# A change to a kernel

A Trainium2 kernel in raw Bass. Each change is traced through the code before it is run; then its result is given, and at the end why.

## The inputs

From the reference program:

~~~python
D_MODEL = 1024
BATCH = 1
SEQ = 512
DEPTH = 2
DEC_BATCH = 8
DEC_SEQ = 8
PAST_LEN = 2048
PAGE_SIZE = 128
N_EVEN = (DEPTH + 1) // 2
N_ODD = DEPTH // 2
RMS_EPS = 1e-6
D_A = D_MODEL // 2
POOL_WINDOWS = (2, 4, 8, 16)
POOL_GROUP = D_A // len(POOL_WINDOWS)
POOL_HIST = max(POOL_WINDOWS) - 1
H_B = 4
HD_B = 64
D_B = H_B * 2 * HD_B
Q_BLOCK = 128
D_C = D_MODEL // 2
CONV_W = 3
D_WINDOWS = ((128, 1), (512, 4), (2048, 16))
H_DG = 8
HD_D = 64
D_DG = H_DG * HD_D
D_FF = 4 * D_MODEL
D_IN_AB = D_A + 3 * D_B
D_IN_CD = 3 * D_C + 3 * len(D_WINDOWS) * D_DG
D_MIX_AB = D_A + D_B
D_MIX_CD = D_C + D_DG
kernel_name = "hybrid_pool_diffattn_shortconv_dilated_step"
_drawn_inputs = setup_inputs
def setup_inputs(seed: int = 0) -> dict:
    key = jax.random.key(seed)
    ks = jax.random.split(key, 24)
    f32 = jnp.float32
    n_pages = PAST_LEN // PAGE_SIZE
    n_pool = (DEC_BATCH * n_pages * 5) // 4
    def nrm(k, shape, scale=1.0):
        return jax.random.normal(k, shape, f32) * scale
    page_table = jax.random.permutation(ks[0], n_pool)[:DEC_BATCH * n_pages].reshape(DEC_BATCH, n_pages).astype(jnp.int32)
    d_bufs = [nrm(ks[1 + g], (N_ODD, DEC_BATCH, min(w, PAST_LEN), 2, H_DG, HD_D)) for g, (w, _) in enumerate(D_WINDOWS)]
    return {
        'x_prompt': nrm(ks[4], (BATCH, SEQ, D_MODEL)),
        'x_sample': nrm(ks[5], (DEC_BATCH, DEC_SEQ, D_MODEL)),
        'state_a_pool': nrm(ks[6], (N_EVEN, DEC_BATCH, POOL_HIST, D_A)),
        'cache_b_kv': nrm(ks[7], (N_EVEN, n_pool, PAGE_SIZE, 2, H_B, 2 * HD_B)),
        'state_c_conv': nrm(ks[8], (N_ODD, DEC_BATCH, CONV_W - 1, D_C)),
        'cache_d0_kv': d_bufs[0],
        'cache_d1_kv': d_bufs[1],
        'cache_d2_kv': d_bufs[2],
        'page_table': page_table,
        'norm_mix_g': 1.0 + nrm(ks[9], (DEPTH, D_MODEL), 0.05),
        'norm_mlp_g': 1.0 + nrm(ks[10], (DEPTH, D_MODEL), 0.05),
        'norm_out_g': 1.0 + nrm(ks[11], (D_MODEL,), 0.05),
        'w_in_ab': nrm(ks[12], (N_EVEN, D_MODEL, D_IN_AB), D_MODEL ** -0.5),
        'w_out_ab': nrm(ks[13], (N_EVEN, D_MIX_AB, D_MODEL), D_MIX_AB ** -0.5),
        'a_mix': nrm(ks[14], (N_EVEN, len(POOL_WINDOWS), POOL_GROUP, POOL_GROUP), POOL_GROUP ** -0.5),
        'a_scale': 1.0 + nrm(ks[15], (N_EVEN, D_A), 0.1),
        'b_lam': nrm(ks[16], (N_EVEN, 4, HD_B), 0.1),
        'b_subln_g': 1.0 + nrm(ks[17], (N_EVEN, 2 * HD_B), 0.05),
        'w_in_cd': nrm(ks[18], (N_ODD, D_MODEL, D_IN_CD), D_MODEL ** -0.5),
        'w_out_cd': nrm(ks[19], (N_ODD, D_MIX_CD, D_MODEL), D_MIX_CD ** -0.5),
        'c_conv_w': nrm(ks[20], (N_ODD, CONV_W, D_C), CONV_W ** -0.5),
        'w_up': nrm(ks[21], (DEPTH, D_MODEL, D_FF), D_MODEL ** -0.5),
        'w_down': nrm(ks[22], (DEPTH, D_FF, D_MODEL), D_FF ** -0.5),
    }
def setup_inputs(seed=0):
    import zlib
    import numpy as np
    out = dict(_drawn_inputs(seed))
    spreads = {}
    factors = {}
    for name, (base, spread) in spreads.items():
        noise = np.random.default_rng([zlib.crc32(name.encode()), seed]).standard_normal(out[name].shape)
        drawn = base * np.exp(spread * noise) if base else spread * noise
        out[name] = __import__('jax').numpy.asarray(drawn.astype(out[name].dtype))
    for name, factor in factors.items():
        out[name] = (out[name] * factor).astype(out[name].dtype)
    return out
~~~

## The kernel

This version passes the check below. Parts that the changes do not touch are left out, as marked.

~~~python
from contextlib import ExitStack, contextmanager
import numpy as np
import concourse.bass as bass
from concourse import mybir
F32 = mybir.dt.float32
F32R = mybir.dt.float32r
I32 = mybir.dt.int32
ALU = mybir.AluOpType
ACT = mybir.ActivationFunctionType
AX = mybir.AxisListType
ds = bass.ds
P = 128
D = 1024
KT_N = D // P
SEQ, NB, TS = 512, 8, 8
NS = NB * TS
N = SEQ + NS
NH = N // 2
EPS = 1e-6
# ... lines 20 to 27 left out
T_OC = T_CD + 48
T_M1 = T_OC + 8
T_END = T_M1 + 64
# ... lines 31 to 75 left out
class Tally:
    def __init__(self):
        self.n, self.terms = 0, []
    def add(self, k=1):
# ... lines 80 to 96 left out
def build(nc, a):
    with ExitStack() as ctx:
        sem = lambda name: ctx.enter_context(nc.semaphore(name))
        pp = [ctx.enter_context(nc.psum_tensor(f"pp{i}", [P, 1024], F32)) for i in range(4)]
        bank = [pp[i // 2][:, 512 * (i % 2):512 * (i % 2) + 512] for i in range(8)]
        halves = [pp[i][:, :].rearrange("p (h c) -> p h c", h=2)[:, :, 0:NH] for i in range(4)]
        acc = pp[0:2]
# ... lines 104 to 106 left out
        ctx.enter_context(nc.sbuf_tensor("whole_map", [P, total], F32))
# ... lines 108 to 113 left out
        W_X, W_A, W_B = 0, KT_N * N, 3 * KT_N * N
        W_RAW = W_B + 2 * KT_N * N
        W_W = W_RAW + 4096
        W_PROJ = W_W + 4096
        W_TMP = W_PROJ + 16 * N
        W_CONST = W_TMP + 6 * N
        W_G = W_CONST + NC_
        W_S = W_G + 64
        x = at("x", W_X, KT_N * N)
        a_hi, a_lo = at("a_hi", W_A, KT_N * N, F32R), at("a_lo", W_A + KT_N * N, KT_N * N, F32R)
        b_hi, b_lo = at("b_hi", W_B, KT_N * N, F32R), at("b_lo", W_B + KT_N * N, KT_N * N, F32R)
        xk = tiles(x, 8)
# ... lines 126 to 129 left out
        raw_v = [t[:, :].rearrange("p (k j n) -> p k j n", k=KT_N, j=2) for t in raw]
        whi_v = [t[:, :].rearrange("p (k n) -> p k n", k=KT_N) for t in whi]
        wlo_v = [t[:, :].rearrange("p (k n) -> p k n", k=KT_N) for t in wlo]
        proj = at("proj", W_PROJ, 16 * N)
        pk = tiles(proj, 16)
        rnorm = at("rnorm", W_TMP, N)
        r_h = rnorm[:, :].rearrange("p (h c) -> p h c", h=2)
        zbuf = at("zbuf", W_TMP + N, 2 * N)
        sqbuf = at("sqbuf", W_TMP + 3 * N, 2 * N)
        sqsum = at("sqsum", W_TMP + 5 * N, N)
        dummy = at("dummy", total - 8, 1)
        con = at("con", W_CONST, NC_)
        gains = at("gains", W_G, 64)
        cc = lambda n: con[:, C[n][0]:C[n][0] + C[n][1]]
        ident, ones = cc("ident"), cc("ones")
        G_MIX, G_MLP, G_OUT, G_SCALE, G_CONV, G_SUBLN = 0, 16, 32, 40, 44, 56
        W_AX = W_A + 4 * 2048
        W_BH, W_BL = W_B + 4 * N, W_B + KT_N * N + 4 * N
# ... lines 148 to 150 left out
        x_tok = at("x_tok", W_PROJ, 5 * D)[:, :].rearrange("p (t d) -> p t d", d=D)
# ... lines 152 to 154 left out
        kring0, vring0 = at("kring_l0", W_B, 2048), at("vring_l0", W_B + KT_N * N, 2048)
# ... lines 156 to 188 left out
        pt_s1 = [at(f"pt_s1{i}", W_W + 1024 + 512 * i, 512) for i in range(2)]
        e_sa = [e2, e_l1]
        q_st1 = at("q_st1", W_W + 3072, 384)[:, :].rearrange("p (g i c) -> p g i c", g=3, i=4)
        staged = [[q_st[:, 0:1, :, :], q_st[:, 1:2, :, :]], [q_st, q_st1]]
        kt_sa = [[t[:, :].rearrange("p (i g n) -> p i g n", i=4, g=4) for t in k] for k in (kt_l0, kt_l1)]
        orun1 = at("orun1", W_W + 2048, 1024)
        o_g = [at("o_g0", W_BH, 4 * N), at("o_g1", W_BL, 4 * N), at("o_g2", W_PROJ + 8 * N, 4 * N)]
        nm = [at(f"nm{g}", W_V + 512 * g, 512) for g in range(3)]
# ... lines 197 to 202 stand in the diff
        S_NEG, S_TMP, S_ALPHA, S_SUM, S_RUN, S_REC, S_COMB = 0, 5, 6, 12, 18, 26, 34
        neg1 = stat1[:, 320:416].rearrange("p (g c h) -> p g c h", g=3, c=4)
        sum1 = stat1[:, 416:512].rearrange("p (g c h) -> p g c h", g=3, c=4)
        negp = stat1[:, 512:544].rearrange("p (c h) -> p c h", c=4)
        sump = stat1[:, 544:576].rearrange("p (c h) -> p c h", c=4)
        samp = [at("samp0", W_STAT, 512), at("samp1", W_STAT, 512)]
        s_const, s_x, s_gain, s_lam, s_hist, s_page = (sem(n) for n in
            ("const_loaded", "x_loaded", "gains_loaded", "lam_loaded", "hist_loaded", "pages_loaded"))
        raw_loaded = [sem(f"raw_loaded{i}") for i in range(2)]
        whi_ready, wlo_ready = sem("whi_ready"), sem("wlo_ready")
        tile_done, acc_free = sem("tile_done"), sem("acc_free")
        ahi_ready, a_ready = sem("ahi_ready"), sem("a_ready")
        bhi_ready, b_ready = sem("bhi_ready"), sem("b_ready")
        xsq_ready, sqs_done = sem("xsq_ready"), sem("sqs_done")
        ms_ready, v_ready, sqrt_ready = sem("ms_ready"), sem("v_ready"), sem("sqrt_ready")
        gain_ps, gain_ready, xt_ps, x_ready = sem("gain_ps"), sem("gain_ready"), sem("xt_ps"), sem("x_ready")
        sq_up = sem("sq_up")
        dve_step, pool_step = sem("dve_step"), sem("pool_step")
        lam_e, lam_d = sem("lam_e"), sem("lam_d")
        outs = [sem(f"outs{i}") for i in range(4)]
        tk_ps, tv_ps, tk_done, tv_done = (sem(n) for n in ("tk_ps", "tv_ps", "tk_done", "tv_done"))
        kout = [sem(f"kout{i}") for i in range(2)]
        vout = sem("vout")
        q_scaled, qs_saved = sem("q_scaled"), sem("qs_saved")
        hist_ps, hist_done, rows_ps, rows_done, rows_out = (sem(n) for n in
            ("hist_ps", "hist_done", "rows_ps", "rows_done", "rows_out"))
        pm_ready, mix_ps = sem("pm_ready"), sem("mix_ps")
        p0_s, p0_m, p0_e, p0_a, p0_t, p0_at, p0_pv, p0_o = (sem(f"p0_{n}") for n in
            ("s", "m", "e", "a", "t", "at", "pv", "o"))
        p1_s, p1_m, p1_e, p1_t, p1_pt, p1_pv, p1_o = (sem(f"p1_{n}") for n in
            ("s", "m", "e", "t", "pt", "pv", "o"))
        sub_sq, sub_ms, sub_v, sub_r, sub_t = (sem(f"sub_{n}") for n in ("sq", "ms", "v", "r", "t"))
        SS = []
        for L in range(2):
            SS.append({n: sem(f"sa{L}_{n}") for n in
                       ("k00", "k01", "k10", "k11", "v00", "v01", "v10", "v11", "q", "kt_ps", "kt_a", "kt_d", "s", "neg", "e", "pt_ps", "pt",
                        "o_ps", "o", "fin", "fin_ps", "fin_d")})
# ... lines 240 to 246 stand in the diff
            if g == 1:
                return v.rearrange("p (l r) -> p r l", r=4)[:, c, :]
            return v.rearrange("p (l c r) -> p c r l", c=4, r=4)[:, c, :, :]
        def proj_cols(v, g, c):
            return tok_cols(v, g if g < 2 else 0, c)
        units1, items1 = [[], [], []], []
        for g in range(3):
# ... lines 254 to 273 left out
        SCORES, WEIGHTS, OUTPUT = bank[2], bank[3], bank[6][:, 0:P]
        P0_SCORES, P0_WEIGHTS, P0_OUTPUT = pp[2], bank[7], bank[7][:, 0:P]
# ... lines 276 to 279 left out
        P1_SCORES, P1_WEIGHTS, P1_OUTPUT, CB_BANKS = bank[4], bank[5], bank[7], (bank[4], bank[5], bank[7])
# ... lines 281 to 328 left out
        def _(sp):
# ... lines 330 to 342 left out
            def mlp_weights(L, t0):
                up, down = a["w_up"][L], a["w_down"][L].rearrange("(c k) n -> c k n", c=4)
                with sp.Fori(0, 4) as c:
# ... lines 346 to 348 left out
                    with sp.Fori(0, 2) as i:
                        for s in range(2):
                            sp.wait_ge(wlo_ready, (c * 8 + i * 2 + (t0 // 2 + 4 + s)) * 2 - 2)
                            sp.dma_start(raw_v[s].rearrange("p k j n -> p k (j n)"),
                                         down[ds(c, 1), :, ds(i * 512 + 256 * s, 256)]
# ... lines 354 to 402 left out
            sp.dma_start(x_tok[0:NS, 4, :], a["x_sample"].rearrange("b t d -> (b t) d")).then_inc(s_x, 16)
# ... lines 404 to 418 left out
            sp.dma_start(a["new_pool_sample"][0][:, 7:15, :], e2[0][NS:P, :]).then_inc(rows_out, 16)
# ... lines 420 to 430 left out
            for g, (first, end) in enumerate(((1, 7), (7, 10), (10, 12))):
# ... lines 432 to 434 left out
                if g == 0:
                    sp.wait_ge(rows_done, 2)
                    sp.dma_start(a["new_conv_prompt"][0, 0], e2[0][NS - 2:NS, :]).then_inc(rows_out, 16)
                    for j in range(2):
                        sp.dma_start(a["new_conv_sample"][0][:, j, :], e2[0][NS + 6 + j:P:8, :]).then_inc(rows_out, 16)
# ... lines 440 to 448 left out
            for t in range(5):
                sp.wait_ge(yt_done, t + 1)
                if t < 4:
                    sp.dma_start(a["y_prompt"][0, P * t:P * t + P, :], y_tok[:, t, :]).then_inc(outs[2], 16)
                else:
                    sp.dma_start(a["y_sample"].rearrange("b t d -> (b t) d"), y_tok[0:NS, t, :]).then_inc(outs[2], 16)
# ... lines 455 to 460 left out
        def _(pe):
            def dense(group, n_groups, m_hi, m_lo, ready, ready_base, hook=None, peel=False):
                def four(G, first):
                    for q in range(4):
                        s = q % 2
                        pe.wait_ge(wlo_ready, G * 4 + (q + 1))
                        pe.wait_ge(acc_free, G * 4 + (q + 1))
                        for k in range(KT_N):
                            if first and q == 0:
                                pe.wait_ge(ready, ready_base + (k + 1))
                            for n, (w, m) in enumerate(((whi_v, m_hi), (whi_v, m_lo), (wlo_v, m_hi))):
                                for h in range(2):
                                    last = pe.matmul(acc_h[s][:, h, :], w[s][:, k, :], m[:, k, NH * h:NH * h + NH],
                                                     start=(k == 0 and n == 0), stop=(k == KT_N - 1 and n == 2))
                        last.then_inc(tile_done, 1)
                        if hook and first and q == 0:
                            hook()
                done = 0
                if peel or n_groups == 1:
                    four(group(0), True)
                    done = 1
                if n_groups - done == 1:
                    four(group(done), done == 0)
                elif n_groups > done:
                    with pe.Fori(done, n_groups) as i:
                        four(group(i), done == 0)
            def mean_square(f):
                def go():
                    pe.wait_ge(sqs_done, 8 * (f + 1))
                    for h in range(2):
                        last = pe.matmul(halves[2][:, h, :], ones, sqsum[:, NH * h:NH * h + NH], start=True, stop=True)
                    last.then_inc(ms_ready, 1)
                return go
            def mlp(L, t0):
                G0, fa, fb = t0 // 4, 8 * (1 + 2 * L), (8, 48)[L]
# ... lines 496 to 500 left out
            def token_major(T, kb, g):
                for c in range(5):
                    for kv, (ps, done) in enumerate(((tk_ps, tk_done), (tv_ps, tv_done))):
# ... lines 504 to 506 left out
                        rows = P if c < 4 else NS
# ... lines 508 to 597 left out
            pe.transpose(bank[7][:, 0:57], gain_rows[0:57, :], ident[0:57, 0:57]).then_inc(gain_ps, 1)
            pe.wait_ge(s_x, 32)
            for k in range(KT_N):
                if k >= 2:
                    pe.wait_ge(x_ready, k - 1)
                for t in range(5):
                    rows = P if t < 4 else NS
# ... lines 605 to 614 left out
            pe.wait_ge(acc_free, 2 + T_AB + 4)
            rows_of(0)
            dense(lambda i: i + 1, 3, ahk, alk, a_ready, 0)
            pe.wait_ge(acc_free, 2 + T_AB + 16)
# ... lines 619 to 664 left out
            for h in range(4):
# ... lines 666 to 670 left out
                for f in range(2):
                    last = pe.matmul(halves[1 + h % 2][:, f, :], ones, zbuf[:, N * (h % 2) + NH * f:N * (h % 2) + NH * f + NH],
# ... lines 673 to 678 left out
            dense(lambda i: i + T_CD // 4, 3, ahk, alk, a_ready, 16, hook=mean_square(2), peel=True)
            pe.wait_ge(acc_free, 2 + T_CD + 12)
            pe.wait_ge(s_hist, 48)
            for i in range(4):
                last = pe.transpose(bank[6][:, 16 * i:16 * i + 16], conv_tok[0:16, P * i:P * i + P], ident[0:16, 0:16])
# ... lines 684 to 687 left out
            def group_scores(g, it, bk):
                _, c, par, kc, _ = items1[it]
                for t in range(4):
                    r = 64 * par
                    last = pe.matmul(bk[:, P * t:P * t + P], proj_cols(pk[r:r + 64, t, 0:SEQ], g, c),
                                     proj_cols(pk[r:r + 64, 4 + t, 0:SEQ], g, kc), start=True, stop=True)
                last.then_inc(p1_s, 1)
            def group_weights(it, bk):
                pe.wait_ge(p1_e, it + 1)
                for t in range(4):
                    last = pe.transpose(bk[:, P * t:P * t + P], e2[it % 2][:, P * t:P * t + P], ident)
# ... lines 699 to 708 left out
            for g in range(3):
                dense(lambda i: i + (T_CD // 4 + 3 + 3 * g), 3, ahk, alk, a_ready, 16,
                      hook=conv_rows if g == 0 else None, peel=(g == 0))
                pe.wait_ge(acc_free, 2 + T_CD + 12 * (g + 2))
# ... lines 713 to 719 left out
                for s in range(8 + 2 if g < 2 else 0):
                    if s < 8:
                        for it in units1[g][s][2]:
                            if it >= 4:
                                pe.wait_ge(p1_e, it - 3)
                            group_scores(g, it, bank[it % 4])
                    if 1 <= s <= 8:
                        for it in units1[g][s - 1][2]:
                            if it >= 2:
                                pe.wait_ge(p1_pt, it - 1)
                            group_weights(it, bank[4 + it % 2])
                    if s >= 2:
# ... lines 732 to 737 left out
                        group_product(g, s - 2, bank[6 + u // 2 % 2])
# ... lines 739 to 751 left out
            def statistics(n):
# ... lines 753 to 757 left out
                for g in range(3):
                    for c in range(4):
                        last = pe.transpose(CB_BANKS[g][0:8, P * c:P * c + P], (neg1, sum1)[n][:, g, c, :], ident)
# ... lines 761 to 773 left out
                beside(b, i, 27, factors, 3)
            pe.wait_ge(tk_done, 20)
            pe.wait_ge(tv_done, 20)
            pe.wait_ge(p1_e, units1[2][0][2][0])
            pe.wait_ge(p1_pt, units1[2][0][2][0])
            sample_attention(1, pt_s1, prompt_work)
            pe.wait_ge(cb_u, 4)
            sample_finish(1, orun1, samp[1])
# ... lines 782 to 797 stand in the diff
            def link(ins):
                ins.then_inc(dve_step, 1)
                dve.wait_ge(dve_step, steps.add())
            def split_lo(G, q):
                j = q % 2
                dve.wait_ge(whi_ready, G * 4 + (q + 1))
                dve.tensor_tensor(wlo_v[j], raw_v[q // 2][:, :, j, :], whi_v[j].bitcast(F32),
                                  ALU.subtract).then_inc(wlo_ready, 1)
            def dense(group, n_groups, evac, post=None, peel=False, hook=None, static=False, last=False):
                def four(G, i):
                    for q in range(4):
                        dve.wait_ge(tile_done, G * 4 + (q + 1))
                        if hook and q == 0 and isinstance(i, int) and i == 0:
                            hook()
                        evac(G, i, q)
                        if not (last and q >= 2 and i == n_groups - 1):
                            split_lo(*((G, q + 2) if q < 2 else (G + 1, q - 2)))
                        if post:
                            post(G, i, q)
                done = 0
                while done < n_groups and (static or n_groups - done == 1 or (peel and done == 0)):
                    four(group(done), done)
                    done += 1
                if done < n_groups:
                    with dve.Fori(done, n_groups) as i:
                        four(group(i), i)
            def rms(f):
                def go():
                    dve.wait_ge(ms_ready, f + 1)
                    dve.tensor_scalar(r_h, halves[2], 1.0 / D, EPS, ALU.mult, ALU.add).then_inc(v_ready, 1)
                    dve.wait_ge(sqrt_ready, f + 1)
                    link(dve.reciprocal(rnorm[:, :], rnorm[:, :]))
                return go
            def to_proj(group0=0):
                def evac(G, i, q):
                    dst = proj[:, ds(i * (4 * N) + (4 * group0 + q) * N, N)].rearrange("p (h c) -> p h c", h=2)
                    dve.tensor_tensor(dst, acc_h[q % 2], r_h, ALU.mult).then_inc(acc_free, 1)
                return evac
            def to_proj_streams(group0=0):
                L0 = NH // 16
                def evac(G, i, q):
                    dst = proj[:, ds(i * (4 * N) + (4 * group0 + q) * N, N)]
                    dp = dst[:, 0:SEQ].rearrange("p (r l) -> p r l", r=16)
                    rl = lambda v: v.rearrange("p (l r) -> p r l", r=16)
                    a0, a1 = acc_h[q % 2][:, 0, :], acc_h[q % 2][:, 1, :]
                    dve.tensor_tensor(dp[:, :, 0:L0], rl(a0), rl(rnorm[:, 0:NH]), ALU.mult)
                    dve.tensor_tensor(dp[:, :, L0:32], rl(a1[:, 0:SEQ - NH]), rl(rnorm[:, NH:SEQ]), ALU.mult)
                    dve.tensor_tensor(dst[:, SEQ:N], a1[:, SEQ - NH:NH], rnorm[:, SEQ:N], ALU.mult).then_inc(acc_free, 1)
                return evac
            def up(G, i, q):
                j = q % 2
                z = zbuf[:, N * j:N * j + N]
                dve.tensor_tensor(z.rearrange("p (h c) -> p h c", h=2), acc_h[j], r_h, ALU.mult).then_inc(acc_free, 1)
                dve.wait_ge(acc_free, G * 4 + (q + 3))
                dve.scalar_tensor_tensor(out=sqbuf[:, N * j:N * j + N], in0=z, scalar=0.0, in1=z, op0=ALU.max,
                                         op1=ALU.mult).then_inc(sq_up, 1)
            def up_post(b0):
                def post(G, i, q):
# ... lines 856 to 860 left out
            def down(G, i, q):
                xt = x[:, ds(i * (4 * N) + q * N, N)].rearrange("p (h c) -> p h c", h=2)
                dve.tensor_tensor(xt, xt, acc_h[q % 2], ALU.add).then_inc(acc_free, 1)
            def fin_post(f, gcol):
                def post(G, i, q):
                    k = 4 * i + q
                    dve.wait_ge(ahi_ready, 8 * f + k + 1)
                    dve.scalar_tensor_tensor(out=alk[:, k, :], in0=xk[:, k, :], scalar=gains[:, gcol + k:gcol + k + 1],
# ... lines 869 to 874 stand in the diff
                dense(lambda i: i + (G0 + 2), 2, down)
                with dve.Fori(1, 3) as c:
                    dense(lambda i: c * 4 + (i + G0), 2, up, up_post(c * 8 + fb))
                    dense(lambda i: c * 4 + (i + (G0 + 2)), 2, down)
                dense(lambda i: i + (G0 + 12), 2, up, up_post(24 + fb))
# ... lines 880 to 886 stand in the diff
                    if c == 0 and T:
                        dve.wait_ge(vout, 16 * V_STORES[T - 1])
                    dst, rows = (v_all[:, c, :], P) if c < 4 else (v_s[0:NS, g, :], NS)
                    dve.tensor_copy(dst, bank[6 + c % 2][0:rows, :]).then_inc(tv_done, 1)
            def sample_attention(L, orun, stat, other_work):
                B, S = BLK[L], SS[L]
                neg = lambda i: stat[:, S_NEG + i:S_NEG + i + 1]
                tmp = stat[:, S_TMP:S_TMP + 1]
                ob, run = stat[:, 300:428], stat[:, 510:511]
                def keys(b, i, pages):
                    for p in pages:
# ... lines 898 to 900 left out
                        dve.tensor_copy(kt_sa[L][i % 2][:, :, p, :], bank[1].rearrange("p (i n) -> p i n", i=4)
                                        ).then_inc(S["kt_d"], 1)
                def maximum(b, i):
                    dve.wait_ge(S["s"], b * 5 + (i + 1))
                    sb = SCORES
                    w = P * B["pages"][i] if i < 4 else NS * B["new"]
                    if i < 4 and B["mask"][i]:
                        m = B["mask"][i]
                        sv = sb[:, 0:w].rearrange("p (g n) -> p g n", n=P)
                        if m == "g0m":
                            link(dve.tensor_tensor(sb[:, 0:8], sb[:, 0:8], cc("g0m"), ALU.add))
                        else:
                            rm = {"rm2a": cc("rm2")[:, 0:4], "rm2b": cc("rm2")[:, 4:8], "rm1": cc("rm1")}[m]
                            link(dve.tensor_tensor(sv, sv, rm.unsqueeze(2).broadcast_to([P, 4, P]), ALU.add))
                            if m == "rm1":
                                link(dve.tensor_tensor(sv[:, :, 0], sv[:, :, 0], cc("k01"), ALU.add))
                    if i == 4:
                        sv = sb[:, 0:w].rearrange("p (g n) -> p g n", n=NS)
                        mv = cc("selfm").rearrange("p (g n) -> p g n", g=3)
                        link(dve.tensor_tensor(sv, sv, mv[:, 0:B["new"], ds(b * (-8) + 56, NS)], ALU.add))
# ... lines 921 to 926 left out
                def output(b, i):
# ... lines 928 to 937 left out
                    else:
                        link(dve.scalar_tensor_tensor(out=rdst, in0=run, scalar=al, in1=su, op0=ALU.mult, op1=ALU.add))
                        dve.scalar_tensor_tensor(out=odst, in0=ob, scalar=al, in1=pv, op0=ALU.mult,
                                                 op1=ALU.add).then_inc(S["o"], 1)
# ... lines 942 to 955 left out
            def sample_finish(L, orun, stat, o_feat):
# ... lines 957 to 960 left out
                link(dve.reciprocal(rec, stat[:, S_RUN:S_RUN + 8]))
                if L == 0:
                    link(dve.tensor_scalar(rec, rec, neglam[:, 1:2], None, ALU.mult))
                else:
                    ov = orun[:, :].rearrange("p (b e) -> p b e", b=NB)
                    for hf in range(2):
                        o2 = ov[:, :, 64 * hf:64 * hf + 64]
                        link(dve.tensor_scalar(o2, o2, cc("halfm")[:, hf:hf + 1], None, ALU.mult))
                dve.tensor_tensor(comb, cc("sel").unsqueeze(1).broadcast_to([P, NB, 32]),
                                  rec.unsqueeze(2).broadcast_to([P, NB, 32]), ALU.mult).then_inc(S["fin"], 1)
                dve.wait_ge(S["fin_ps"], 1)
                for t in range(4):
                    last = dve.tensor_copy(o_feat[:, t, SEQ:N].rearrange("p (b t) -> p b t", b=NB),
                                           bank[0][:, 0:256].rearrange("p (b i t) -> p b i t", b=NB, i=4)[:, :, t, :])
                last.then_inc(S["fin_d"], 1)
            dve.wait_ge(gain_ps, 1)
            dve.tensor_copy(gains[:, 0:57], bank[7][:, 0:57]).then_inc(gain_ready, 1)
            dve.wait_ge(s_const, 16)
            dve.tensor_scalar(dummy[:, :], cc("ones")[:, 0:1], 1.0, None, ALU.mult).then_inc(acc_free, 2)
            for k in range(KT_N + 1):
                if k < KT_N:
                    dve.wait_ge(xt_ps, k + 1)
                    dve.tensor_copy(xk[:, k, :], acc[k % 2][:, 0:N]).then_inc(x_ready, 1)
# ... lines 984 to 990 left out
            link(dve.tensor_tensor(lt, lv[:, :, 0, :], lv[:, :, 1, :], ALU.mult))
            dve.tensor_reduce(lam_t[:, 128:130], lt, AX.X, ALU.add).then_inc(lam_d, 1)
            dve.wait_ge(lam_e, 1)
            link(dve.tensor_tensor(neglam[:, 0:1], lam_t[:, 131:132], lam_t[:, 130:131], ALU.subtract))
            link(dve.tensor_scalar(neglam[:, 0:1], neglam[:, 0:1], -LAM_INIT, None, ALU.add))
            link(dve.scalar_tensor_tensor(out=neglam[:, 1:2], in0=cc("m01")[:, 1:2], scalar=neglam[:, 0:1],
                                          in1=cc("m01")[:, 0:1], op0=ALU.mult, op1=ALU.add))
            dense(lambda i: i, 1, to_proj(), peel=True, hook=rms(0))
            dve.wait_ge(hist_ps, 1)
            dve.tensor_copy(hist_f.rearrange("p g b c -> p g (b c)"),
                            bank[6].rearrange("p (g w) -> p g w", g=4)[:, :, 0:120]).then_inc(hist_done, 1)
            dve.wait_ge(rows_ps, 1)
            dve.tensor_copy(e2[0][:, :], bank[7]).then_inc(rows_done, 1)
            dense(lambda i: i + 1, 3, to_proj(1))
            dve.wait_ge(acc_free, 2 + T_AB + 16)
            dve.tensor_scalar(proj[:, 4 * N:8 * N], proj[:, 4 * N:8 * N], 0.125, None, ALU.mult).then_inc(q_scaled, 1)
# ... lines 1007 to 1019 left out
            def prompt_combine(n):
# ... lines 1021 to 1026 left out
                dve.scalar_tensor_tensor(out=e0, in0=e1, scalar=rs0[:, u, 1:2], in1=e0, op0=ALU.mult,
                                         op1=ALU.add).then_inc(p0_a, 1)
# ... lines 1029 to 1036 left out
            for g in range(4):
                dve.wait_ge(bhi_ready, g + 1)
                dve.scalar_tensor_tensor(out=blk[:, g, :].rearrange("p (h c) -> p h c", h=2), in0=acc_h[g % 2],
                                         scalar=gains[:, G_SCALE + g:G_SCALE + g + 1],
                                         in1=bhk[:, g, :].bitcast(F32).rearrange("p (h c) -> p h c", h=2),
                                         op0=ALU.mult, op1=ALU.subtract).then_inc(b_ready, 1)
            dve.wait_ge(p0_o, 16)
            for h in range(4):
# ... lines 1045 to 1047 left out
                dve.tensor_scalar(t1h, halves[1 + h % 2], 1.0 / P, EPS, ALU.mult, ALU.add).then_inc(sub_v, 1)
# ... lines 1049 to 1052 left out
                dve.tensor_scalar(t1, t1, 1.0 - LAM_INIT, None, ALU.mult).then_inc(sub_t, 1)
# ... lines 1054 to 1058 left out
            dve.wait_ge(acc_free, 2 + T_CD + 12)
# ... lines 1060 to 1066 left out
            dve.tensor_copy(dummy[:, :], cc("ones")[:, 0:1]).then_inc(pm_ready, 1)
            for k in range(4):
# ... lines 1069 to 1072 left out
                for j in (1, 0):
# ... lines 1074 to 1076 left out
                    link(dve.scalar_tensor_tensor(out=y[:, d:SEQ], in0=z[:, 0:SEQ - d], scalar=w[j], in1=y[:, d:SEQ],
                                                  op0=ALU.mult, op1=ALU.add))
                dve.tensor_tensor(y, y, pk[:, k, :], ALU.mult).then_inc(sub_t, 1)
            dve.wait_ge(rows_ps, 2)
            dve.tensor_copy(e2[0][:, :], bank[7]).then_inc(rows_done, 1)
            def group_maximum(g, n, scores):
                c, par, its = units1[g][n]
                d = neg1[:, g, c, 4 * par:4 * par + 4]
                for k, it in enumerate(its):
                    dve.wait_ge(p1_s, it + 1)
                    sv = scores(it).rearrange("p (h n) -> p h n", h=4)
                    link(dve.tensor_tensor(sv, sv, cc(items1[it][4]).unsqueeze(1).broadcast_to([P, 4, P]), ALU.add))
# ... lines 1089 to 1096 left out
            def group_output(g, n, bk):
# ... lines 1098 to 1100 left out
                for i in range(4):
                    dst, sr = tok_cols(og[:, i, 0:SEQ], g, units1[g][n][0]), src[:, i, :]
# ... lines 1103 to 1106 left out
            for g in range(3):
# ... lines 1108 to 1120 left out
                dve.wait_ge(acc_free, 2 + T_CD + 12 * (g + 2))
                dve.tensor_scalar(proj[:, 0:4 * N], proj[:, 0:4 * N], 0.125, None, ALU.mult).then_inc(q_scaled, 1)
# ... lines 1123 to 1125 left out
                for s in range(8 + 2 if g < 2 else 0):
                    if s < 8:
                        group_maximum(g, s, lambda it: bank[it % 4])
                    if s >= 2 and s % 2:
                        group_output(g, s - 2, bank[6 + (8 * g + s - 2) // 2 % 2])
            low = e2[0][0:8, :]
            def total_sums():
                dve.wait_ge(p1_e, len(items1))
                s0 = sum1[:, 0, 1:4, :]
                dve.tensor_tensor(s0, s0, sump[:, 1:4, :], ALU.add).then_inc(cb_t, 1)
# ... lines 1136 to 1158 left out
            def group_factors():
                dve.wait_ge(cb_e, 3)
                for g in range(3):
                    last = dve.tensor_tensor(sm[g][0:8, :], sm[g][0:8, :], nm[g][0:8, :], ALU.mult)
                link(last)
                link(dve.tensor_tensor(low, sm[0][0:8, :], sm[1][0:8, :], ALU.add))
                link(dve.tensor_tensor(low, low, sm[2][0:8, :], ALU.add))
                link(dve.reciprocal(low, low))
                for g in range(3):
                    last = dve.tensor_tensor(nm[g][0:8, :], nm[g][0:8, :], low, ALU.mult)
                last.then_inc(cb_c, 1)
            of1 = tiles(o_g[0], 4)
            def combine(t):
                dve.wait_ge(cb_ps, t + 1)
                for g in range(3):
                    o = tiles(o_g[g], 4)[:, t, 0:SEQ]
                    last = dve.tensor_tensor(o, o, CB_BANKS[g][:, :], ALU.mult)
                last.then_inc(cb_u, 1)
                dve.wait_ge(cb_u, t + 1)
                o = of1[:, t, 0:SEQ]
                link(dve.tensor_tensor(o, o, tiles(o_g[1], 4)[:, t, 0:SEQ], ALU.add))
                link(dve.tensor_tensor(o, o, tiles(o_g[2], 4)[:, t, 0:SEQ], ALU.add))
# ... lines 1181 to 1192 left out
            split_lo(T_OC // 4, 0)
            split_lo(T_OC // 4, 1)
            for t in range(4):
                t1 = sqbuf[:, N * (t % 2):N * (t % 2) + N]
                if t == 0:
                    dve.wait_ge(SS[1]["fin_ps"], 1)
                dve.tensor_copy(t1, of1[:, t, :]).then_inc(sub_t, 1)
                dve.wait_ge(bhi_ready, 45 + t)
# ... lines 1201 to 1215 stand in the diff
                j = q % 2
                if j == 0:
                    act.wait_ge(raw_loaded[q // 2], G * 16 + 16)
                act.activation(whi_v[j], raw_v[q // 2][:, :, j, :], ACT.Copy).then_inc(whi_ready, 1)
            def dense(group, n_groups, post=None, peel=False, hook=None, static=False, last=False):
                def four(G, i):
                    for q in range(4):
                        act.wait_ge(tile_done, G * 4 + (q + 1))
                        if not (last and q >= 2 and i == n_groups - 1):
                            split_hi(*((G, q + 2) if q < 2 else (G + 1, q - 2)))
                        if hook and q == 0 and isinstance(i, int) and i == 0:
                            hook()
                        if post:
                            post(G, i, q)
                done = 0
                while done < n_groups and (static or n_groups - done == 1 or (peel and done == 0)):
                    four(group(done), done)
                    done += 1
                if done < n_groups:
                    with act.Fori(done, n_groups) as i:
                        four(group(i), i)
            def root(f):
                def go():
                    act.wait_ge(v_ready, f + 1)
                    act.activation(rnorm[:, :], rnorm[:, :], ACT.Sqrt).then_inc(sqrt_ready, 1)
                return go
            def up_post(s0, b0):
                def post(G, i, q):
                    act.wait_ge(sq_up, s0 + i * 4 + (q + 1))
                    act.activation(b_hi[:, ds(i * (4 * N) + q * N, N)], sqbuf[:, N * (q % 2):N * (q % 2) + N],
                                   ACT.Copy).then_inc(bhi_ready, 1)
                return post
            def fin_post(f, gcol, ready, r0, hi=True, square=True):
                def post(G, i, q):
                    k = 4 * i + q
                    act.wait_ge(ready, r0 + k + 1)
                    if hi:
                        act.activation(ahk[:, k, :], xk[:, k, :], ACT.Copy,
                                       scale=gains[:, gcol + k:gcol + k + 1]).then_inc(ahi_ready, 1)
                    if not square:
                        return
                    if 8 * f + k >= 2:
                        act.wait_ge(sqs_done, 8 * f + k - 1)
                    act.activation(zbuf[:, N * (k % 2):N * (k % 2) + N], xk[:, k, :], ACT.Square).then_inc(xsq_ready, 1)
                return post
            def mlp(L, t0):
                G0, fb = t0 // 4, (8, 48)[L]
                dense(lambda i: i + G0, 2, up_post(32 * L, fb), peel=True, hook=root(1 + 2 * L))
                dense(lambda i: i + (G0 + 2), 2)
                with act.Fori(1, 3) as c:
                    dense(lambda i: c * 4 + (i + G0), 2, up_post(c * 8 + 32 * L, fb))
                    dense(lambda i: c * 4 + (i + (G0 + 2)), 2)
                dense(lambda i: i + (G0 + 12), 2, up_post(24 + 32 * L, fb))
                dense(lambda i: i + (G0 + 14), 2,
                      fin_post(2 + 2 * L, G_MIX + 8, acc_free, 2 + t0 + 56, hi=(L == 0)), static=True, last=(L == 1))
            def token_major(T):
                for c in range(5):
# ... lines 1273 to 1276 left out
                    rows = P if c < 4 else NS
                    act.activation(k_tok[n % 2][0:rows, :], bank[4 + c % 2][0:rows, :], ACT.Copy).then_inc(tk_done, 1)
            def sample_attention(L, pt, stat, other_work):
                B, S = BLK[L], SS[L]
                def keys(b, i, pages):
                    for p in pages:
# ... lines 1283 to 1285 left out
                        act.activation(kt_sa[L][i % 2][:, :, p, :], bank[0].rearrange("p (i n) -> p i n", i=4),
                                       ACT.Copy).then_inc(S["kt_a"], 1)
                def sequence(b):
                    for i in range(5):
# ... lines 1290 to 1292 left out
                        if i:
                            act.activation(stat[:, S_ALPHA + i:S_ALPHA + i + 1],
                                           stat[:, S_NEG + i - 1:S_NEG + i], ACT.Exp, bias=neg, scale=-1.0)
                        at_least(act, S["pt_ps"], b * 5 + i)
                        w = P * B["pages"][i] if i < 4 else NS * B["new"]
# ... lines 1298 to 1301 left out
                        n, w = (B["pages"][i], P) if i < 4 else (B["new"], NS)
                        act.activation(pt[i % 2][0:w, 0:P * n], WEIGHTS[0:w, 0:P * n],
                                       ACT.Copy).then_inc(S["pt"], 1)
# ... lines 1305 to 1309 left out
            for k in range(KT_N + 2):
                if k < KT_N:
# ... lines 1312 to 1318 left out
            dense(lambda i: i, 4, peel=True, hook=root(0))
            token_major(0)
            def prompt_stage(s):
# ... lines 1322 to 1331 left out
                if s >= 1:
# ... lines 1333 to 1337 left out
                    act.activation(pt_p0[n % 2][:, 0:nk], P0_WEIGHTS[:, 0:nk], ACT.Copy).then_inc(p0_at, 1)
            sample_attention(0, pt_l0, samp[0], lambda b, i: beside(b, i, 1, prompt_stage, 16))
            for g in range(4):
                act.wait_ge(mix_ps, g + 1)
                act.activation(bhk[:, g, :].rearrange("p (h c) -> p h c", h=2), acc_h[g % 2], ACT.Copy,
                               scale=gains[:, G_SCALE + g:G_SCALE + g + 1]).then_inc(bhi_ready, 1)
            of0 = tiles(o_feat0, 4)
            act.wait_ge(SS[0]["fin_d"], 1)
            for h in range(4 + 1):
# ... lines 1347 to 1350 left out
                if h >= 1:
                    t1 = sqbuf[:, N * ((h - 1) % 2):N * ((h - 1) % 2) + N]
                    act.wait_ge(sub_v, h)
                    act.activation(t1, t1, ACT.Sqrt).then_inc(sub_r, 1)
                    act.wait_ge(sub_t, h)
                    act.activation(bhk[:, 3 + h, :], t1, ACT.Copy).then_inc(bhi_ready, 1)
            dense(lambda i: i + T_OA // 4, 2, fin_post(1, G_MLP, acc_free, 2 + T_OA), static=True)
            mlp(0, T_M0)
            dense(lambda i: i + T_CD // 4, 3, peel=True, hook=root(2))
# ... lines 1360 to 1371 left out
            def group_weights(g, n, weights):
                for it in units1[g][n][2]:
# ... lines 1374 to 1376 left out
                    act.activation(pt_l1[it % 2][:, :], weights(it)[:, :], ACT.Copy).then_inc(p1_pt, 1)
            for g in range(3):
                if g < 2:
                    dense(lambda i: i + (T_CD // 4 + 3 + 3 * g), 3)
                    for k in range(4 if g == 0 else 0):
                        act.wait_ge(sub_t, 4 + k + 1)
                        act.activation(bhk[:, k, :], cv[:, N * k:N * k + N], ACT.Copy).then_inc(bhi_ready, 1)
# ... lines 1384 to 1389 left out
                for s in range(8 + 1 if g < 2 else 0):
                    if s < 8:
                        group_exp(g, s, lambda it: bank[it % 4])
                    if s >= 1:
                        group_weights(g, s - 1, lambda it: bank[4 + it % 2])
# ... lines 1395 to 1405 left out
                once(b, i, 25, relative)
            act.wait_ge(qs_saved, 8)
            sample_attention(1, pt_s1, samp[1], prompt_work)
            act.wait_ge(SS[1]["fin_ps"], 1)
            split_hi(T_OC // 4, 0)
            split_hi(T_OC // 4, 1)
            for t in range(4):
                act.wait_ge(sub_t, 8 + t + 1)
# ... lines 1414 to 1425 stand in the diff
            def link(ins):
                ins.then_inc(pool_step, 1)
                pool.wait_ge(pool_step, steps.add())
            def sum_squares(f):
                for k in range(KT_N):
                    pool.wait_ge(xsq_ready, 8 * f + k + 1)
                    src = zbuf[:, N * (k % 2):N * (k % 2) + N]
                    if k == 0:
                        if f:
                            pool.wait_ge(ms_ready, f)
                        pool.tensor_copy(sqsum[:, :], src).then_inc(sqs_done, 1)
                    else:
                        pool.wait_ge(sqs_done, 8 * f + k)
                        pool.tensor_tensor(sqsum[:, :], sqsum[:, :], src, ALU.add).then_inc(sqs_done, 1)
            def save_samples(n, g, qb):
                pool.wait_ge(q_scaled, n)
                pool.tensor_copy(q_s[:, g, :, :], pk[:, qb:qb + 4, SEQ:N]).then_inc(qs_saved, 1)
                pool.tensor_copy(k_s[:, g, :, :], pk[:, qb + 4:qb + 8, SEQ:N]).then_inc(qs_saved, 1)
# ... lines 1444 to 1473 left out
            pool.memset(q_st, 0.0).then_inc(q_zero, 1)
            pool.wait_ge(q_zero, 1)
# ... lines 1476 to 1483 left out
            for g in range(4):
                w = 2 << g
                u = pk[:, g, 0:SEQ]
                us = pk[:, g, SEQ:N].rearrange("p (b c) -> p b c", b=NB)
# ... lines 1488 to 1492 left out
                for j in range(g + 1):
                    d, s, k = pool_a[:, (j + 1) % 2, :], pool_a[:, j % 2, :], 1 << j
                    ss_, sd = pool_s[:, j % 2, :, :], pool_s[:, (j + 1) % 2, :, :]
                    pool.tensor_tensor(sd[:, :, 2 * k - 1:23], ss_[:, :, 2 * k - 1:23], ss_[:, :, k - 1:23 - k], ALU.add)
                    link(pool.tensor_tensor(d[:, 16:528], s[:, 16:528], s[:, 16 - k:528 - k], ALU.add))
                m, ms = pool_a[:, (g + 1) % 2, :], pool_s[:, (g + 1) % 2, :, 15:23]
                pool.tensor_tensor(m[:, 16:16 + w - 1], m[:, 16:16 + w - 1], cc("rtab")[:, 0:w - 1], ALU.mult)
                pool.tensor_scalar(ms, ms, 1.0 / w, None, ALU.mult)
                link(pool.tensor_scalar(m[:, 16 + w - 1:528], m[:, 16 + w - 1:528], 1.0 / w, None, ALU.mult))
# ... lines 1502 to 1510 left out
            def piece(g, b, row, rows, cut):
                dst, src = kept(g)
                f = lambda v, r: (v[ds(b, 1), ds(r, rows), :].rearrange("o t f -> (o t f)")
# ... lines 1514 to 1524 left out
            pool.memset(q_st1, 0.0).then_inc(q_zero, 1)
            pool.wait_ge(q_zero, 2)
            stage_queries(1, 3)
            sum_squares(3)
            for q in range(4):
                pool.wait_ge(tile_done, T_M1 + 2 * q + 1)
                piece(2, NB - 1, QROWS * q, QROWS, QROWS * 1024 // 32)
            with pool.Fori(0, NB) as b:
                pool.wait_ge(tile_done, b * 2 + (T_M1 + 9))
                piece(1, b, 0, WIN[1] - TS, (WIN[1] - TS) * 1024 // 32)
            for b in range(0, NB, 4):
                pool.wait_ge(tile_done, T_M1 + 25 + b // 2)
# ... lines 1537 to 1540 left out
_SHAPES = [("y_prompt", (1, SEQ, D)), ("y_sample", (NB, TS, D)), ("new_pool_prompt", (1, 1, 15, 512)),
           ("new_pool_sample", (1, NB, 15, 512)), ("new_bkv_prompt", (1, 1, SEQ, 2, 4, 128)),
           ("new_bkv_sample", (1, NB, TS, 2, 4, 128)), ("new_conv_prompt", (1, 1, 2, 512)),
           ("new_conv_sample", (1, NB, 2, 512))]
for _g in range(3):
    _SHAPES += [(f"new_d{_g}_prompt", (1, 1, min(WIN[_g], SEQ), 2, 8, 64)),
# ... lines 1547 to 1561 left out
~~~

## The check

Each version is built for the chip and then run in the instruction-level simulator with its race detector on. The run must end, and the outputs must be finite and agree with the reference within bounds. A version can fail by a data race, a semaphore race, a deadlock, NaN or inf, wrong values, a read of memory that it has not written, or a refusal by the build. The simulator fills memory that was never written with NaN and refuses most reads of bytes that still belong to an earlier tile. The race detector takes semaphore waits and drains, with what follows from them, as order. Queue order serves between TensorE's matmuls and transposes, except in the row-tile case below; on another engine it does not order a compute instruction's write after an earlier compute instruction's read, whatever the distance. It also counts as data races, when nothing orders them, two engines on one PSUM bank and 32-partition quadrant, reads included; two matmuls from different row tiles of one tiling mode into one bank and quadrant; and two Pool instructions in which different Q7 cores both read or both write the same 16 partitions, the cores being counted from each operand's start partition. A wait on an engine's compute instruction covers its earlier compute instructions. Most reads of SBUF or PSUM bytes last written under another tensor's name are refused, padding included.

## Change 1, to the kernel above

~~~diff
--- before.py
+++ after.py
@@ -197,6 +197,8 @@
         sm = [at(f"sm{g}", W_V + 1536 + 512 * g, 512) for g in range(3)]
         y_feat = at("y_feat", W_A, KT_N * N)
         y_tok = at("y_tok", W_PROJ, 5 * D)[:, :].rearrange("p (t d) -> p t d", d=D)
+        y_ps = [pp[3], pp[0], pp[1], pp[3], pp[0]]
+        r_tok = rnorm[:, 0:5]
         neg0 = stat0[:, 0:4].rearrange("p (u m) -> p u m", u=2)
         sum0 = stat0[:, 4:8].rearrange("p (u m) -> p u m", u=2)
         rs0 = stat0[:, 8:12].rearrange("p (u m) -> p u m", u=2)
@@ -240,7 +242,7 @@
         cb_t, cb_d, cb_v, cb_x, cb_e, cb_c, cb_ps, cb_u = (sem(f"cb_{n}") for n in
             ("t", "d", "v", "x", "e", "c", "ps", "u"))
         y_ready, yt_ps, yt_done = sem("y_ready"), sem("yt_ps"), sem("yt_done")
-        q_zero = sem("q_zero")
+        q_zero, rtok_ready = sem("q_zero"), sem("rtok_ready")
         def tok_cols(v, g, c):
             if g == 0:
                 return v[:, 128 * c:128 * c + 128]
@@ -782,16 +784,26 @@
             pe.wait_ge(SS[1]["fin_d"], 1)
             dense(lambda i: i + T_OC // 4, 2, bhk, blk, b_ready, 40)
             mlp(1, T_M1)
-            mean_square(4)()
+            def transpose_result(t):
+                rows = P if t < 4 else NS
+                if t >= 3:
+                    pe.wait_ge(yt_done, t - 2)
+                for k in range(KT_N):
+                    pe.wait_ge(y_ready, k + 1)
+                    last = pe.transpose(y_ps[t][0:rows, P * k:P * k + P],
+                                        y_feat[:, N * k + P * t:N * k + P * t + rows], ident)
+                last.then_inc(yt_ps, 1)
+            transpose_result(0)
+            pe.wait_ge(sqs_done, 8 * 5)
             for t in range(5):
                 rows = P if t < 4 else NS
-                pe.wait_ge(y_ready, 8)
-                if t >= 2:
-                    pe.wait_ge(yt_done, t - 1)
-                for k in range(KT_N):
-                    last = pe.transpose(acc[t % 2][0:rows, P * k:P * k + P], y_feat[:, N * k + P * t:N * k + P * t + rows],
-                                        ident)
-                last.then_inc(yt_ps, 1)
+                last = pe.matmul(bank[4][0:rows, t:t + 1], sqsum[:, P * t:P * t + rows], ones[:, 0:1],
+                                 start=True, stop=True)
+            last = pe.matmul(bank[4][NS:P, 4:5], sqsum[:, SEQ:N], ones[:, 0:1], start=True, stop=True)
+            last.then_inc(ms_ready, 1)
+            pe.wait_ge(acc_free, 2 + T_END)
+            for t in range(1, 5):
+                transpose_result(t)
         @block.vector
         def _(dve):
             steps = Tally()
@@ -869,6 +881,11 @@
                                              in1=ahk[:, k, :].bitcast(F32), op0=ALU.mult,
                                              op1=ALU.subtract).then_inc(a_ready, 1)
                 return post
+            def result_post(G, i, q):
+                k = 4 * i + q
+                dve.wait_ge(acc_free, 2 + T_M1 + 56 + k + 1)
+                dve.tensor_scalar(y_feat[:, N * k:N * k + N], xk[:, k, :], gains[:, G_OUT + k:G_OUT + k + 1], None,
+                                  ALU.mult).then_inc(y_ready, 1)
             def mlp(L, t0):
                 G0, fb = t0 // 4, (8, 48)[L]
                 dense(lambda i: i + G0, 2, up, up_post(fb), peel=True, hook=rms(1 + 2 * L))
@@ -880,7 +897,7 @@
                 if L == 0:
                     dense(lambda i: i + (G0 + 14), 2, down, fin_post(2, G_MIX + 8), static=True)
                 else:
-                    dense(lambda i: i + (G0 + 14), 2, down, static=True, last=True)
+                    dense(lambda i: i + (G0 + 14), 2, down, result_post, static=True, last=True)
             def token_major(T, g):
                 for c in range(5):
                     dve.wait_ge(tv_ps, 5 * T + c + 1)
@@ -1201,15 +1218,15 @@
                 dve.tensor_tensor(blk[:, 4 + t, :], t1, bhk[:, 4 + t, :].bitcast(F32), ALU.subtract).then_inc(b_ready, 1)
             dense(lambda i: i + T_OC // 4, 2, down, fin_post(3, G_MLP + 8), static=True)
             mlp(1, T_M1)
-            rms(4)()
-            for k in range(KT_N):
-                dve.scalar_tensor_tensor(out=y_feat[:, N * k:N * k + N], in0=xk[:, k, :],
-                                         scalar=gains[:, G_OUT + k:G_OUT + k + 1], in1=rnorm[:, :], op0=ALU.mult,
-                                         op1=ALU.mult).then_inc(y_ready, 1)
+            dve.wait_ge(ms_ready, 5)
+            dve.tensor_scalar(r_tok, bank[4][:, 0:5], 1.0 / D, EPS, ALU.mult, ALU.add).then_inc(v_ready, 1)
+            dve.wait_ge(sqrt_ready, 5)
+            dve.reciprocal(r_tok, r_tok).then_inc(rtok_ready, 1)
+            dve.wait_ge(rtok_ready, 1)
             for t in range(1, 5, 2):
                 dve.wait_ge(yt_ps, t + 1)
                 dve.wait_ge(yt_done, t)
-                dve.tensor_copy(y_tok[:, t, :], acc[t % 2][:, :]).then_inc(yt_done, 1)
+                dve.tensor_scalar(y_tok[:, t, :], y_ps[t][:, :], r_tok[:, t:t + 1], None, ALU.mult).then_inc(yt_done, 1)
         @block.scalar
         def _(act):
             def split_hi(G, q, free=True):
@@ -1414,12 +1431,16 @@
                 act.activation(bhk[:, 4 + t, :], sqbuf[:, N * (t % 2):N * (t % 2) + N], ACT.Copy).then_inc(bhi_ready, 1)
             dense(lambda i: i + T_OC // 4, 2, fin_post(3, G_MLP + 8, acc_free, 2 + T_OC), static=True)
             mlp(1, T_M1)
-            root(4)()
+            act.wait_ge(v_ready, 5)
+            act.activation(r_tok, r_tok, ACT.Sqrt).then_inc(sqrt_ready, 1)
+            act.wait_ge(rtok_ready, 1)
             for t in range(0, 5, 2):
                 rows = P if t < 4 else NS
                 act.wait_ge(yt_ps, t + 1)
-                act.wait_ge(yt_done, t)
-                act.activation(y_tok[0:rows, t, :], acc[t % 2][0:rows, :], ACT.Copy).then_inc(yt_done, 1)
+                if t:
+                    act.wait_ge(yt_done, t)
+                act.activation(y_tok[0:rows, t, :], y_ps[t][0:rows, :], ACT.Copy,
+                               scale=r_tok[0:rows, t:t + 1]).then_inc(yt_done, 1)
         @block.gpsimd
         def _(pool):
             steps = Tally()
~~~

### Trace

1. The hunks, in order.
   - `y_ps` lists pp[3], pp[0], pp[1], pp[3], pp[0]; `r_tok` names columns 0 to 4 of `rnorm`.
   - A semaphore `rtok_ready` is added.
   - TensorE: `mean_square(4)` goes. Token 0's transposes move ahead of the sums; six one-column matmuls fill bank[4] columns 0:5; `acc_free` 2 + T_END is awaited; then transposes 1 to 4 follow.
   - VectorE: `result_post` writes `y_feat` in the last down groups.
   - VectorE's end: the `[P,5]` statistics, a reciprocal with `rtok_ready`, and odd tiles scaled out of PSUM.
   - ScalarE's end: Sqrt on `r_tok`, and even tiles copied with a per-partition scale.

2. Algebra. Before, y = x·g·r in feature layout, then a transpose. Now x·g is transposed, and r, which depends only on the token, multiplies after the transpose, where tokens are partitions. Tile t, partition p is token 128t+p, and `r_tok[p,t]` comes from `sqsum[:, P*t + p]` summed against `ones[:, 0:1]`. As stated on the Trainium skill's TensorE page, a matmul gives lhsT.T @ rhs, so M is the token and N is 1. The factor 1/D, EPS, Sqrt and reciprocal are kept. G_OUT is 32, and `gains` has 57 written columns. The values agree.

3. Counts in `result_post`. The final dense has G = T_M1/4 + 14, so tile k has index T_M1 + 56 + k, and `down` raises `acc_free` to 2 + T_M1 + 56 + k + 1. For k = 0 the wait is 2 + T_M1 + 57, for k = 3 it is +60, and for k = 7 it is 2 + T_M1 + 64 = 2 + T_END. VectorE thus waits on its own `x` write before reading xk. `static=True` makes i an integer, so `4 * i + q` indexes statically. `y_ready` ends at 8.

4. Does the earlier `y_feat` write hit a live a_hi? `y_feat` is W_A for KT_N*N, exactly a_hi's bytes. The last reads are TensorE's `m_hi` in up groups G0+12 and G0+13; the final down uses the b buffers. VectorE passed `tile_done` for those groups in `dense`, before `evac`, and that covers the matmuls. ScalarE does not rewrite ahk: `hi=(L == 0)` is False for L = 1. VectorE's own ahk reads in `fin_post(3)` raise `a_ready`, which TensorE waits for before the `tile_done` that VectorE later awaits. The bytes are free.

5. Transposing tile 0. For each k TensorE waits `y_ready` k+1, and VectorE raises it in order, so every slice read is complete and under the name `y_feat`. The target is pp[3], banks 6 and 7, 8·128 = 1024 columns. Its last earlier readers are the attention and combine code; VectorE and ScalarE are past those before the out-projection, whose `b_ready` and `acc_free` waits TensorE has taken. Accumulation is in pp[0] and pp[1], so no down evacuation shares these banks.

6. Can TensorE's wait for `y_ready` stall the tail? All matmuls of the last group are issued before it. VectorE needs only `tile_done` and `whi_ready`; with `last=True` the final splits are skipped on both engines. ScalarE's squares need `acc_free` and `sqs_done`. No one needs tile 0's transposes before that, so no cycle.

7. The sums. `sqs_done` 40 is five rounds of eight; the Pool line calling `sum_squares(4)` is left out, but the removed `mean_square(4)` had the same wait of 8·5. That round's first step needs `ms_ready` 4, given by round 3. `sqsum` is read under its own name.

8. bank[4] is the first half of pp[2]. Its last reader of note, `rms(3)`, precedes many `acc_free` increments that TensorE awaited. Columns 0 to 3 get 128 partitions; column 4 gets 0:64, and then `bank[4][NS:P, 4:5]` gets 64:128 from the same 64 tokens. So the read `bank[4][:, 0:5]` finds every element written; the upper half of `r_tok` column 4 is a harmless finite duplicate. All six use start, which clears flags and not data by the skill's PSUM page, and nothing accumulates.

9. Is the output at partition 64 legal? M is 64 at start 64, which ends at 128; the TensorE page takes the column tile from the output's start, at 0/32/64/96. K is 128 on every one, so all share one row tile, and the two halves of column 4 are in different quadrants. Operands are F32 on both sides.

10. Is `ms_ready` 5 complete for VectorE? It sits on the last of the six, and a wait on an engine's compute instruction covers its earlier compute instructions. TensorE afterwards touches pp[0], pp[1] and pp[3] only, so nothing meets VectorE's read on bank 4.

11. `r_tok` overwrites part of `rnorm`. The last readers are VectorE's `up` multiplies; each raises `acc_free`, and later VectorE waits on `acc_free` cover them, so the write after those reads is ordered by waits and not by queue alone. Then `v_ready` 5, ScalarE Sqrt in place, `sqrt_ready` 5, reciprocal, `rtok_ready` 1. Rounds 0 to 3 gave 4 on the first two. VectorE and ScalarE both wait on `rtok_ready` before using the scalars, which avoids the stale same-engine scalar.

12. Tiles 1 to 4. Tile 1 writes pp[0] and tile 2 pp[1]: both need the last down evacuations, and `acc_free` 2 + T_END closes that. Tile 3 rewrites pp[3] after `yt_done` 1; tile 4 rewrites pp[0] after `yt_done` 2.

13. What does `yt_done` 1 mean? Tile 0 has no wait, tile 1 waits 1, tile 2 waits 2, tile 3 waits 3, tile 4 waits 4. The two incrementing engines are thus chained, and value 1 can only be tile 0, value 2 only tile 1. No alternative increment can meet a wait. TensorE writes tile 1 in pp[0] while ScalarE reads pp[3]: different banks.

14. Operands. `tensor_scalar` takes one PSUM input and a `[P,1]` SBUF scalar; ScalarE Copy with an SBUF scale column already stands in `fin_post`. Tile 4 uses rows 0:64 throughout. `y_tok` lies in `proj`, 5120 of 9216 columns; its writes come after `rtok_ready`, behind all projection work, and the output DMAs wait `yt_done` t+1.

15. Weighing. The early `y_feat` write and the partition-64 matmul are the riskiest additions. The first closes at VectorE's `tile_done` wait after the last up group; the second is a permitted column tile. No fault was found, so the version is expected to pass, with a small remainder for the builder's view of that matmul and for left-out lines.

Verdict before the run: it passes the check (chance of passing: 88 in 100).

### Result

The version passed the check.

## Why change 1 passed

A near version failed with a data race:

~~~text
PsumBankConflict: PSUM bank conflict (core 0): PE WRITE(pp0) and the earlier DVE READ(pp0) both use PSUM bank 0, partitions 0-31, and nothing orders them: the earlier instruction is DVE instruction #1494 and engine PE is only synchronized with DVE instructions through #1492.
Prior Instruction I-13995 : DVE TensorTensor wait:S[tile_done]>=207 out=[dt.float32@x_49_set+3456:[[4608, 128], [1, 576]]] in=[dt.float32@x_49_set+3456:[[4608, 128], [1, 576]], dt.float32@pp0_set:[[1024, 128], [512, 2], [1, 288]]] op=AluOpType.add  update:S[acc_free]++1
[cut]
~~~

From that version to this one:

~~~diff
--- before.py
+++ after.py
@@ -198,5 +198,5 @@
         y_feat = at("y_feat", W_A, KT_N * N)
         y_tok = at("y_tok", W_PROJ, 5 * D)[:, :].rearrange("p (t d) -> p t d", d=D)
-        y_ps = [pp[0], pp[1], pp[3], pp[0], pp[1]]
+        y_ps = [pp[3], pp[0], pp[1], pp[3], pp[0]]
         r_tok = rnorm[:, 0:5]
         neg0 = stat0[:, 0:4].rearrange("p (u m) -> p u m", u=2)
@@ -802,4 +802,5 @@
             last = pe.matmul(bank[4][NS:P, 4:5], sqsum[:, SEQ:N], ones[:, 0:1], start=True, stop=True)
             last.then_inc(ms_ready, 1)
+            pe.wait_ge(acc_free, 2 + T_END)
             for t in range(1, 5):
                 transpose_result(t)
~~~

The place most easily broken is the point where transposes start to overwrite PSUM tiles that the last `down` groups still use as accumulators. `dense` alternates `acc_h[q % 2]`, and VectorE reads it in `down` with `.then_inc(acc_free, 1)`.

In the near version `y_ps[0]` was pp[0], and `transpose_result(0)` waits only for `y_ready`. TensorE runs `pe.wait_ge(y_ready, 1)` and writes bank 0 at once. That value is raised after tile k = 0. TensorE's own `acc_free` wait for tile 7's matmuls covers the evacuations through k = 5, but VectorE's `down` read of pp0 for k = 6 can still be to come. The message shows exactly this: PE WRITE(pp0) against a DVE TensorTensor that reads pp0, with PE synchronized only through #1492, two before #1494. Its x offset, 3456 = 6·576, makes it tile k = 6.

Here tile 0 goes to pp[3], which the down accumulation does not use. The tiles in pp[0] and pp[1] come after `pe.wait_ge(acc_free, 2 + T_END)`, the count that tile 7's `down` raises, so all eight evacuations are done. Tile 0's last wait, `y_ready` 8, already implies that count, because VectorE raises it after tile 7's `down`; the move of tile 0 to pp[3] is what removes the reported fault. Reuse then follows `yt_done`: tile 3 takes pp[3] after 1, tile 4 takes pp[0] after 2. The deciding rule, that two engines on one bank and quadrant must be ordered, reads included, is on the skill's PSUM page and in the message.

The trace in hindsight. Steps 5 and 12 decided it: tile 0 in pp[3] is apart from the down accumulators, and `acc_free` 2 + T_END precedes the writes to pp[0] and pp[1]. The near run confirms the first of these, tile 0 in pp[0], as the hazard; it does not test the second, since `y_ready` 8 already orders the later tiles behind all eight evacuations.

Step 14 says "5120 of 9216 columns": `proj` has 16·N = 16·576 = 9216 and `y_tok` 5·1024 = 5120, so the numbers stand.

Step 7 rested on the left-out Pool call of `sum_squares(4)`, and the pp[3] readers of step 5 and bank[4] readers of step 8 lie partly in left-out lines. The pass settles these for the simulator, and the builder's acceptance of the matmul at partition 64; the chip was not run.

To carry over. When PE output is moved ahead into PSUM tiles that serve as accumulators, check that the wait before its first write covers the last evacuation of that bank, not only the readiness of the new operand.
